# A change to a kernel

A Trainium2 kernel in Tile for eight cores. Each change is traced through the code before it is run; then its result is given, and at the end why.

## The inputs

From the reference program:

~~~python
D_MODEL = 1024
BATCH = 1
SEQ = 512
DEPTH = 2
D_MIX = D_MODEL
CA = D_MIX // 2
A_GROUPS = 8
CONV_WIDTH = 31
CB = D_MIX // 2
GB = 4
DB = CB // GB
CHUNK = 128
N_HEADS = 16
HEAD_DIM = D_MIX // N_HEADS
Q_BLOCK = 128
D_FF = 2816
N_EVEN = (DEPTH + 1) // 2
N_ODD = DEPTH // 2
EPS = 1e-6
kernel_name = "hybrid_conv_gmlp_stickbreaking_macaron"
_drawn_inputs = setup_float32
def setup_float32(seed: int = 0) -> dict:
    key = jax.random.key(0)
    ks = iter(jax.random.split(key, 32))
    f32 = jnp.float32
    def nrm(shape, fan_in):
        return jax.random.normal(next(ks), shape, f32) * (fan_in ** -0.5)
    def gain(shape):
        return 1.0 + 0.02 * jax.random.normal(next(ks), shape, f32)
    def bias(shape, s=0.02):
        return s * jax.random.normal(next(ks), shape, f32)
    return {
        "x": jax.random.normal(next(ks), (BATCH, SEQ, D_MODEL), f32),
        "g_ffn1": gain((DEPTH, D_MODEL)),
        "w_ffn1_gate": nrm((DEPTH, D_MODEL, D_FF), D_MODEL),
        "w_ffn1_up": nrm((DEPTH, D_MODEL, D_FF), D_MODEL),
        "w_ffn1_down": nrm((DEPTH, D_FF, D_MODEL), D_FF),
        "g_mix": gain((DEPTH, D_MODEL)),
        "w_in_ab": nrm((N_EVEN, D_MODEL, 2 * CA + 2 * CB), D_MODEL),
        "conv_w": nrm((N_EVEN, CONV_WIDTH, CA), CONV_WIDTH),
        "conv_b": bias((N_EVEN, CA)),
        "ln_a_g": gain((N_EVEN, CA)),
        "ln_a_b": bias((N_EVEN, CA)),
        "ln_v_g": gain((N_EVEN, GB, DB)),
        "ln_v_b": bias((N_EVEN, GB, DB)),
        "sp_w": nrm((N_EVEN, GB, CHUNK, CHUNK), CHUNK),
        "sp_b": 1.0 + bias((N_EVEN, GB, CHUNK), 0.1),
        "w_out_ab": nrm((N_EVEN, CA + CB, D_MODEL), CA + CB),
        "w_qkv": nrm((N_ODD, D_MODEL, 3 * D_MIX), D_MODEL),
        "w_o": nrm((N_ODD, D_MIX, D_MODEL), D_MIX),
        "g_ffn2": gain((DEPTH, D_MODEL)),
        "w_ffn2_gate": nrm((DEPTH, D_MODEL, D_FF), D_MODEL),
        "w_ffn2_up": nrm((DEPTH, D_MODEL, D_FF), D_MODEL),
        "w_ffn2_down": nrm((DEPTH, D_FF, D_MODEL), D_FF),
        "g_final": gain((D_MODEL,)),
    }
def setup_float32(seed=0):
    import zlib
    import numpy as np
    out = dict(_drawn_inputs(seed))
    spreads = {}
    factors = {'g_ffn1': 4.817,
     'g_mix': 2.753,
     'conv_b': 3.974,
     'ln_a_g': 7.214,
     'ln_a_b': 7.502,
     'ln_v_g': 7.275,
     'ln_v_b': 7.749,
     'g_ffn2': 6.987,
     'g_final': 2.824}
    for name, (base, spread) in spreads.items():
        noise = np.random.default_rng([zlib.crc32(name.encode()), seed]).standard_normal(out[name].shape)
        drawn = base * np.exp(spread * noise) if base else spread * noise
        out[name] = __import__('jax').numpy.asarray(drawn.astype(out[name].dtype))
    for name, factor in factors.items():
        out[name] = (out[name] * factor).astype(out[name].dtype)
    return out
def setup_inputs():
    return {k: jnp.asarray(v).astype(jnp.bfloat16) for k, v in setup_float32(0).items()}
~~~

## The kernel

This version passes the check below.

~~~python
from concourse import mybir
import concourse.bass as bass
from concourse.masks import make_identity
G = [list(range(8))]
BF = mybir.dt.bfloat16
F32 = mybir.dt.float32
ACT = mybir.ActivationFunctionType
ALU = mybir.AluOpType
AX = mybir.AxisListType
EPS = 1e-6
ALL8 = ("core_a", "core_b", "hbm")
def input_shard_spec():
    spec = {}
    for n in ("ffn1", "ffn2"):
        spec[f"w_{n}_gate"] = (None, None, ALL8)
        spec[f"w_{n}_up"] = (None, None, ALL8)
        spec[f"w_{n}_down"] = (None, ALL8, None)
    spec["conv_w"] = (None, None, ALL8)
    spec["conv_b"] = (None, ALL8)
    spec["ln_a_g"] = (None, ALL8)
    spec["ln_a_b"] = (None, ALL8)
    spec["ln_v_g"] = (None, ("core_a", "core_b"), "hbm")
    spec["ln_v_b"] = (None, ("core_a", "core_b"), "hbm")
    spec["sp_w"] = (None, ("core_a", "core_b"), None, None)
    spec["sp_b"] = (None, ("core_a", "core_b"), None)
    spec["w_o"] = (None, ALL8, None)
    return spec
def kernel(tc, ins, outs):
    nc = tc.nc
    out = outs[0]
    from contextlib import ExitStack
    ctx = ExitStack()
    with ctx:
        const = ctx.enter_context(tc.sbuf_pool(name="const", bufs=1))
        wp = ctx.enter_context(tc.sbuf_pool(name="wp", bufs=1))
        hp = ctx.enter_context(tc.sbuf_pool(name="hp", bufs=2))
        work = ctx.enter_context(tc.sbuf_pool(name="work", bufs=2))
        psm = ctx.enter_context(tc.psum_pool(name="psm", bufs=6))
        pst = ctx.enter_context(tc.psum_pool(name="pst", bufs=2))
        pid = nc.sync.partition_id()
        E_ = mybir.EngineType
        ctx.enter_context(tc.manual_schedule(engines={E_.PE, E_.Activation, E_.DVE, E_.Pool, E_.SP}))
        W = {}
        flat = {}
        queue = []
        def later(o, i):
            queue.append((o, i))
        def ffn_weights(n, l):
            t = wp.tile([128, 8704], BF, name=f"w_{n}_{l}")
            flat[n, l] = t
            g = t[:, 0:2816].rearrange("p (k f) -> p k f", k=8)
            u = t[:, 2816:5632].rearrange("p (k f) -> p k f", k=8)
            d = t[:, 5632:8704].rearrange("p (k f) -> p k f", k=3)
            W[n, l] = (g, u, d)
            gs = ins[f"w_{n}_gate"][l].rearrange("(k p) f -> p k f", p=128)
            us = ins[f"w_{n}_up"][l].rearrange("(k p) f -> p k f", p=128)
            ds_ = ins[f"w_{n}_down"][l]
            for o, i in ((g, gs), (u, us)):
                for q in range(2):
                    later(o[:, 4 * q:4 * q + 4], i[:, 4 * q:4 * q + 4])
            for q in range(3):
                w = min(128, 352 - 128 * q)
                later(d[0:w, q], ds_[128 * q:128 * q + w])
        def issue(n=1, after=None):
            for _ in range(min(n, len(queue))):
                o, i = queue.pop(0)
                dma = nc.sync.dma_start(out=o, in_=i)
                if after is not None:
                    tc.add_manual_dep(dma.ins, after.ins.name, mybir.DependencyInfo(mybir.DependencyClass.Sync, mybir.DependencyReason.DATA), reason="pace loads")
        warm = const.tile([128, 1], F32, name="warm")
        nc.vector.memset(warm[:], 0.0)
        nc.scalar.activation(warm[:], warm[:], ACT.Silu)
        vrowa = const.tile([16, 128], BF, name="vrowa")
        nc.scalar.dma_start(out=vrowa[:], in_=ins["g_ffn1"][:, :].rearrange("l (k p) -> (l k) p", p=128))
        xt = [const.tile([128, 1024], BF, name=f"xt{i}") for i in range(4)]
        def load_x(i):
            nc.sync.dma_start(out=xt[i][:], in_=ins["x"][0, i * 128:(i + 1) * 128, :])
        load_x(0)
        load_x(1)
        ffn_weights("ffn1", 0)
        issue(4)
        load_x(2)
        load_x(3)
        issue(3)
        xrow = const.tile([64, 1024], BF, name="xrow")
        vrow = const.tile([64, 128], BF, name="vrow")
        nc.vector.memset(vrow[:], 0.0)
        cbrow = const.tile([1, 64], BF, name="cbrow")
        spw = const.tile([128, 128], BF, name="spw")
        spb = const.tile([1, 128], BF, name="spb")
        lvg = const.tile([128, 64], BF, name="lvg")
        lvb = const.tile([128, 64], BF, name="lvb")
        def small_loads():
            nc.sync.dma_start(out=vrow[0:16], in_=ins["g_mix"][:, :].rearrange("l (k p) -> (l k) p", p=128))
            nc.sync.dma_start(out=vrow[16:32], in_=ins["g_ffn2"][:, :].rearrange("l (k p) -> (l k) p", p=128))
            nc.sync.dma_start(out=vrow[32:40], in_=ins["g_final"][:].rearrange("(k p) -> k p", p=128))
            nc.sync.dma_start(out=vrow[41:42, 0:64], in_=ins["ln_a_g"][:, :])
            nc.sync.dma_start(out=vrow[42:43, 0:64], in_=ins["ln_a_b"][:, :])
            nc.sync.dma_start(out=vrow[48:63, :], in_=ins["conv_w"][0, 0:30, :].rearrange("(k j) c -> k (j c)", j=2))
            nc.sync.dma_start(out=vrow[63:64, 0:64], in_=ins["conv_w"][0, 30:31, :])
            nc.sync.dma_start(out=cbrow[:], in_=ins["conv_b"][:, :])
            nc.sync.dma_start(out=spw[:], in_=ins["sp_w"][0, 0])
            nc.sync.dma_start(out=spb[:], in_=ins["sp_b"][0])
            nc.sync.dma_start(out=lvg[:], in_=ins["ln_v_g"][0].to_broadcast([128, 64]))
            nc.sync.dma_start(out=lvb[:], in_=ins["ln_v_b"][0].to_broadcast([128, 64]))
        win = wp.tile([128, 8, 320], BF, name="win")
        wi = ins["w_in_ab"][0].rearrange("(k p) f -> p k f", p=128)
        sib = nc.s_assert_within(pid + 1 - (pid % 2) * 2, 0, 7)
        for j, off in enumerate((pid * 64, pid * 64 + 512, pid * 64 + 1024, pid * 64 + 1536, sib * 64 + 1536)):
            later(win[:, :, 64 * j:64 * j + 64], wi[:, :, bass.ds(off, 64)])
        wout = wp.tile([128, 1024], BF, name="wout")
        for j in range(2):
            later(wout[64 * j:64 * j + 64], ins["w_out_ab"][0, bass.ds(pid * 64 + 512 * j, 64), :])
        ffn_weights("ffn2", 0)
        ffn_weights("ffn1", 1)
        wqkv = wp.tile([128, 8, 384], BF, name="wqkv")
        wq = ins["w_qkv"][0].rearrange("(k p) f -> p k f", p=128)
        for j in range(3):
            for q in range(2):
                later(wqkv[:, 4 * q:4 * q + 4, 128 * j:128 * j + 128], wq[:, 4 * q:4 * q + 4, bass.ds(pid * 128 + 1024 * j, 128)])
        wo = wp.tile([128, 1024], BF, name="wo")
        later(wo[:], ins["w_o"][0])
        ffn_weights("ffn2", 1)
        ones = const.tile([128, 128], BF, name="ones")
        nc.vector.memset(ones[:], 1.0)
        ident = const.tile([128, 128], BF, name="ident")
        make_identity(nc, ident[:])
        mhalf = const.tile([128, 2], F32, name="mhalf")
        nc.vector.memset(mhalf[:], -0.5)
        onesd = const.tile([128, 128], BF, name="onesd")
        nc.vector.memset(onesd[:], 1.0 / 1024.0)
        nones = const.tile([128, 128], BF, name="nones")
        nc.vector.memset(nones[:], -1.0)
        negm = const.tile([128, 128], BF, name="negm")
        nc.vector.memset(negm[:], 0.0)
        ntri = const.tile([128, 128], BF, name="ntri")
        identf = const.tile([128, 128], F32, name="identf")
        nc.vector.tensor_copy(out=identf[:], in_=ident[:])
        apad = const.tile([128, 544], BF, name="apad")
        wps_ = psm.tile([128, 128], F32, name="mm", tag="mm")
        def warm_up(n):
            for _ in range(n):
                nc.tensor.matmul(wps_[:], ones[:], ones[:], start=True, stop=True)
        warm_up(8)
        veca = const.tile([128, 16], F32, name="veca")
        vps = pst.tile([128, 16], BF, name="st", tag="st")
        nc.tensor.transpose(vps[:], vrowa[:], ident[0:16, 0:16])
        nc.vector.tensor_copy(out=veca[:], in_=vps[:])
        vec = const.tile([128, 64], F32, name="vec")
        gcol = {("ffn1", 0): veca[:, 0:8], ("ffn1", 1): veca[:, 8:16], ("mix", 0): vec[:, 0:8], ("mix", 1): vec[:, 8:16],
                ("ffn2", 0): vec[:, 16:24], ("ffn2", 1): vec[:, 24:32], "final": vec[:, 32:40]}
        lag, lab = vec[0:64, 41:42], vec[0:64, 42:43]
        dconv = const.tile([128, 16, 64], BF, name="dconv")
        wsT = const.tile([128, 128], BF, name="wsT")
        hT = [None, None]
        def first_norm(c):
            h = [hp.tile([128, 8, 4, 32], BF, name=f"h{c}{q}", tag=f"h{c}{q}") for q in range(2)]
            r = hp.tile([128, 8, 32], F32, name=f"r{c}", tag=f"r{c}")
            hT[c] = (h, r[:].rearrange("p r t -> p (r t)"))
            g = gcol["ffn1", 0]
            ss = work.tile([128, 2], F32, name=f"ss{c}", bufs=1)
            def moments(j):
                x = xt[2 * c + j]
                bst = work.tile([128, 2, 6], F32, name="bst0")
                for i in range(2):
                    nc.vector.bn_stats(out=bst[:, i, :], in_=x[:, 512 * i:512 * i + 512])
                mv = work.tile([128, 2], F32, name="bmv0")
                nc.vector.bn_aggr(out=mv[:], in_=bst[:])
                m2 = work.tile([128, 1], F32, name="m20")
                nc.vector.scalar_tensor_tensor(out=m2[:], in0=mv[:, 0:1], scalar=mv[:, 0:1], in1=mv[:, 1:2], op0=ALU.mult, op1=ALU.add)
                nc.vector.tensor_scalar_add(out=ss[:, j:j + 1], in0=m2[:], scalar1=EPS)
            if c == 0:
                sq = work.tile([128, 1024], BF, name="sqx", bufs=1)
                nc.scalar.activation(sq[:], xt[0][:], ACT.Square, accum_out=ss[:, 0:1])
            for j in range(2):
                x = xt[2 * c + j]
                for q in range(2):
                    tp = psm.tile([128, 4, 128], BF, name="mm", tag="mm")
                    for k in range(4):
                        kk = 4 * q + k
                        nc.tensor.transpose(tp[:, k, :], x[:, kk * 128:(kk + 1) * 128], ident[:])
                    if q == 0:
                        nc.vector.tensor_tensor(out=h[q][:, 4 * j:4 * j + 4], in0=tp[:].rearrange("p k (r t) -> p r k t", t=32),
                                                in1=g[:, 0:4].unsqueeze(1).unsqueeze(3).to_broadcast([128, 4, 4, 32]), op=ALU.mult)
                    else:
                        for k in range(4):
                            nc.scalar.activation(h[q][:, 4 * j:4 * j + 4, k, :], tp[:, k, :].rearrange("p (r t) -> p r t", t=32), ACT.Copy, scale=g[:, 4 + k:5 + k])
                if c == 0:
                    warm_up(5 + j * 5)
                yield
            if c == 0:
                moments(1)
                nc.vector.tensor_scalar(out=ss[:, 0:1], in0=ss[:, 0:1], scalar1=1.0 / 1024.0, scalar2=EPS, op0=ALU.mult, op1=ALU.add)
            else:
                moments(0)
                yield
                moments(1)
            nc.gpsimd.tensor_tensor(out=ss[:], in0=ss[:], in1=mhalf[:], op=ALU.pow)
            yield
            rps = pst.tile([128, 256], F32, name="st", tag="st")
            for j in range(2):
                nc.tensor.matmul(rps[:, 128 * j:128 * j + 128], ss[:, j:j + 1].to_broadcast([128, 128]), identf[:], start=(j == 0), stop=True, skip_group_check=True)
            nc.vector.tensor_copy(out=r[:].rearrange("p r t -> p (r t)"), in_=rps[:])
            yield
        xo = [const.tile([128, 8, 32], F32, name=f"xo{c}") for c in range(2)]
        def own_x():
            xps = psm.tile([128, 8, 64], BF, name="mm", tag="mm")
            for k in range(8):
                nc.tensor.transpose(xps[:, k, :], xrow[:, k * 128:(k + 1) * 128], ident[0:64, 0:64])
            for c in range(2):
                nc.vector.tensor_copy(out=xo[c][:], in_=xps[:, :, 32 * c:32 * c + 32])
            sq = work.tile([64, 1024], BF, name="sqx", bufs=1)
            ss = work.tile([64, 1], F32, name="sso", bufs=1)
            nc.scalar.activation(sq[:], xrow[:], ACT.Square, accum_out=ss[:])
            nc.vector.tensor_scalar(out=ss[:], in0=ss[:], scalar1=1.0 / 1024.0, scalar2=EPS, op0=ALU.mult, op1=ALU.add)
            nc.gpsimd.tensor_tensor(out=ss[:], in0=ss[:], in1=mhalf[0:64, 0:1], op=ALU.pow)
            own_state.append(ss)
        own_state = []
        def own_rms():
            rps = pst.tile([128, 64], F32, name="st", tag="st")
            nc.tensor.matmul(rps[:], own_state[0][:].to_broadcast([64, 128]), identf[0:64, 0:64], start=True, stop=True)
            rs = const.tile([128, 64], F32, name="ownr0")
            nc.vector.tensor_copy(out=rs[:], in_=rps[:])
            for c in range(2):
                ownr[c] = rs[:, 32 * c:32 * c + 32]
        def more_constants():
            nc.gpsimd.memset(apad[:], 0.0)
            vps = pst.tile([128, 64], BF, name="st", tag="st")
            nc.tensor.transpose(vps[:], vrow[:], ident[0:64, 0:64])
            nc.vector.tensor_copy(out=vec[:], in_=vps[:])
            id2 = const.tile([128, 64], F32, name="id2")
            nc.vector.tensor_add(out=id2[:], in0=ident[:, 0:64], in1=ident[:, 64:128])
            nc.vector.tensor_scalar_mul(out=id2[:], in0=id2[:], scalar1=0.5)
            nc.gpsimd.tensor_tensor(out=dconv[:], in0=id2[:].unsqueeze(1).to_broadcast([128, 16, 64]),
                                    in1=vec[:, 48:64].unsqueeze(2).to_broadcast([128, 16, 64]), op=ALU.mult)
            wps = pst.tile([128, 128], BF, name="st", tag="st")
            nc.tensor.transpose(wps[:], spw[:], ident[:])
            nc.vector.tensor_copy(out=wsT[:], in_=wps[:])
            nc.gpsimd.affine_select(out=wsT[:], in_=wsT[:], compare_op=ALU.is_ge, fill=0.0, base=0,
                                    pattern=[[1, 128]], channel_multiplier=-1)
            nc.gpsimd.affine_select(out=ntri[:], in_=nones[:], compare_op=ALU.is_ge, fill=0.0, base=0,
                                    pattern=[[-1, 128]], channel_multiplier=1)
            nc.gpsimd.affine_select(out=negm[:], in_=negm[:], compare_op=ALU.is_gt, fill=-30000.0, base=0,
                                    pattern=[[1, 128]], channel_multiplier=-1)
        ownr = [None, None]
        def preload(func):
            nc.scalar.activation(warm[:], warm[:], func)
        def rhs_of(h, k):
            return h[k // 4][:, :, k % 4, :]
        def norm_steps(c, stage_recv, scale, gkey, own_r, on_pe, busy_act):
            x = xo[c]
            g = gcol[gkey]
            final = gkey == "final"
            sqs = []
            state = {}
            gather = ExitStack()
            def open_gather(outs, stream):
                state["cc"] = gather.enter_context(tc.collective(replica_groups=G, shared_outs=outs, sems=len(outs), stream=stream))
            def send(i, dst, src, every):
                cc = state["cc"]
                inc = cc.remote_dma_broadcast_einops(dst, src, remote_sem=cc.sems[i], repeat="R P F -> S P R F")
                cc.wait_inc(cc.sems[i], inc, acquire=[every])
            if final:
                xgs = []
            else:
                h = [hp.tile([128, 8, 4, 32], BF, name=f"h{c}{q}", tag=f"h{c}{q}") for q in range(2)]
                r = hp.tile([128, 8, 32], F32, name=f"r{c}", tag=f"r{c}")
            def piece(q):
                if q == 0 and not final:
                    open_gather([h[0][:], h[1][:], r[:]], f"ag{c}")
                xq = x[:, 4 * q:4 * q + 4, :]
                if on_pe:
                    ps = psm.tile([128, 128], F32, name="mm", tag="mm")
                    for R in range(8):
                        nc.tensor.matmul(ps[:], ident[:], stage_recv[q][:, R, :], start=(R == 0), stop=(R == 7))
                    red = ps[:].rearrange("p (m t) -> p m t", t=32)
                else:
                    rt = work.tile([128, 4, 32], F32, name=f"red{c}")
                    nc.vector.tensor_reduce(out=rt[:].rearrange("p m t -> p (m t)"), in_=stage_recv[q][:].rearrange("p r f -> p f r"), axis=AX.X, op=ALU.add)
                    red = rt[:]
                if own_r is None:
                    nc.vector.scalar_tensor_tensor(out=xq, in0=red, scalar=scale, in1=xq, op0=ALU.mult, op1=ALU.add)
                else:
                    rr = work.tile([128, 4, 32], F32, name=f"rr{c}")
                    nc.vector.scalar_tensor_tensor(out=rr[:], in0=red, scalar=scale, in1=own_r.unsqueeze(1).to_broadcast([128, 4, 32]), op0=ALU.mult, op1=ALU.mult)
                    nc.vector.tensor_tensor(out=xq, in0=rr[:], in1=xq, op=ALU.add)
                xg = work.tile([128, 4, 32], BF, name=f"xg{c}")
                nc.vector.tensor_tensor(out=xg[:], in0=xq, in1=g[:, 4 * q:4 * q + 4].unsqueeze(2).to_broadcast([128, 4, 32]), op=ALU.mult)
                sq = work.tile([128, 4, 32], BF, name=f"sq{c}")
                if on_pe and not final:
                    nc.vector.tensor_tensor(out=sq[:], in0=xq, in1=xq, op=ALU.mult)
                else:
                    nc.scalar.activation(sq[:], xq, ACT.Square)
                sqs.append(sq)
                if final:
                    xgs.append(xg)
                    return
                send(q, h[q][:].rearrange("p r m t -> p r (m t)"), xg[:].rearrange("p m t -> p (m t)"), h[q][:])
            def stats():
                sps = pst.tile([32, 1], F32, name="st", tag="st")
                for k in range(8):
                    nc.tensor.matmul(sps[:], sqs[k // 4][:, k % 4, :], onesd[:, 0:1], start=(k == 0), stop=(k == 7))
                ms = work.tile([32, 1], F32, name=f"ms{c}")
                nc.vector.tensor_scalar_add(out=ms[:], in0=sps[:], scalar1=EPS)
                nc.gpsimd.tensor_tensor(out=ms[:], in0=ms[:], in1=mhalf[0:32, 0:1], op=ALU.pow)
                state["ms"] = ms
                if final:
                    for q in range(2):
                        rows = psm.tile([32, 512], BF, name="mm", tag="mm")
                        for k in range(4):
                            nc.tensor.transpose(rows[:, k * 128:(k + 1) * 128], xgs[q][:, k, :], ident[:])
                        state[q] = rows
            def gather_rms():
                rps = pst.tile([128, 32], F32, name="st", tag="st")
                nc.tensor.matmul(rps[:], state["ms"][:].to_broadcast([32, 128]), identf[0:32, 0:32], start=True, stop=True)
                rs = hp.tile([128, 32], F32, name=f"rsend{c}", tag=f"rsend{c}")
                if busy_act:
                    nc.vector.tensor_copy(out=rs[:], in_=rps[:])
                else:
                    nc.scalar.copy(out=rs[:], in_=rps[:])
                send(2, r[:], rs[:], r[:])
                gather.close()
                hT[c] = (h, r[:].rearrange("p r t -> p (r t)"))
                ownr[c] = rs[:]
            def gather_rows():
                every = flat[("ffn1", "ffn2")[c], 0][0:32, 0:8192].rearrange("p (q r f) -> p q r f", q=2, r=8)
                open_gather([every[:, 0], every[:, 1]], f"fin{c}")
                for q in range(2):
                    y = work.tile([32, 512], BF, name=f"y{q}")
                    if q == 0 and c == 1:
                        nc.scalar.activation(y[:], state[q][:], ACT.Copy, scale=state["ms"][:])
                    else:
                        nc.vector.tensor_scalar_mul(out=y[:], in0=state[q][:], scalar1=state["ms"][:])
                    send(q, every[:, q], y[:], every[:, q])
                gather.close()
                for q in range(2):
                    nc.sync.dma_start(out=out[0, 256 * c:256 * c + 256, 512 * q:512 * q + 512].rearrange("(r p) f -> p r f", p=32), in_=every[:, q])
            return [lambda: piece(0), lambda: piece(1), stats, gather_rows if final else gather_rms]
        def project_out(c, lhs, rhs, nk, recvs, done, dve=False):
            exchange = ExitStack()
            for q in range(2):
                recvs.append(hp.tile([128, 8, 128], BF, name=f"recv{c}{q}", tag=f"recv{c}{q}", bufs=1))
            for q in range(2):
                stage = hp.tile([128, 8, 4, 32], BF, name=f"stage{c}{q}", tag=f"stage{c}{q}", bufs=1)
                for m2 in range(2):
                    ps = psm.tile([128, 2, 256], F32, name="mm", tag="mm")
                    for k in range(nk):
                        for mm in range(2):
                            m = 4 * q + 2 * m2 + mm
                            last = nc.tensor.matmul(ps[:, mm, :], lhs(k, m), rhs(k), start=(k == 0 and mm == 0), stop=(k == nk - 1), skip_group_check=True)
                    o = stage[:, :, 2 * m2:2 * m2 + 2, :].rearrange("p s m t -> p m s t")
                    i = ps[:].rearrange("p m (s t) -> p m s t", t=32)
                    if dve == 2 or dve and m2 == 1:
                        nc.vector.tensor_copy(out=o, in_=i)
                    else:
                        nc.scalar.copy(out=o, in_=i)
                    if m2 == 0:
                        yield last
                if q == 0:
                    cc = exchange.enter_context(tc.collective(replica_groups=G, shared_outs=[t[:] for t in recvs], sems=2, stream=f"rs{c}"))
                recv = recvs[q]
                inc = cc.remote_dma_broadcast_einops(recv[:], stage[:].rearrange("p s m t -> p s (m t)"), remote_sem=cc.sems[q], rearrange="R P S F -> S P R F")
                cc.wait_inc(cc.sems[q], inc, acquire=[recv[:]])
                if q == 1:
                    exchange.close()
                    done.append(True)
                yield last
        def ffn(c, key, recvs, done):
            wg, wu, wd = W[key]
            acts = [None] * 3
            pss = {}
            sgs = {}
            def width(m):
                return 128 if m < 2 else 96
            def gate(m, ps):
                mw = width(m)
                r = hT[c][1]
                sg = work.tile([128, 256], F32, name=f"sg{c}{m}", bufs=1)
                gn = work.tile([128, 256], F32, name="gn")
                nc.vector.tensor_tensor(out=gn[0:mw], in0=ps[0:mw], in1=r[0:mw], op=ALU.mult)
                nc.scalar.activation(sg[0:mw], gn[0:mw], ACT.Silu)
                if key == ("ffn2", 1) and c == 1:
                    nc.gpsimd.tensor_tensor(out=sg[0:mw], in0=sg[0:mw], in1=r[0:mw], op=ALU.mult)
                sgs[m] = sg
            first = key == ("ffn1", 0) and c == 0
            for kind, m in (("g", 0), ("g", 1), ("g", 2), ("u", 0), ("u", 1), ("u", 2)) if first else (("g", 0), ("g", 1), ("u", 0), ("g", 2), ("u", 1), ("u", 2)):
                h, r = hT[c]
                mw = width(m)
                w = wg if kind == "g" else wu
                ps = psm.tile([128, 256], F32, name="mm", tag="mm")
                for k in range(8):
                    last = nc.tensor.matmul(ps[0:mw], w[:, k, m * 128:m * 128 + mw], rhs_of(h, k), start=(k == 0), stop=(k == 7))
                if first and m == 0 and kind == "u":
                    next(prep[0])
                    for mm in range(3):
                        gate(mm, pss[mm])
                if kind == "g" and first:
                    pss[m] = ps
                elif kind == "g":
                    gate(m, ps)
                else:
                    a = work.tile([128, 256], BF, name=f"act{c}{m}", bufs=1)
                    nc.vector.tensor_tensor(out=a[0:mw], in0=sgs[m][0:mw], in1=ps[0:mw], op=ALU.mult)
                    acts[m] = a
                yield last
            yield from project_out(c, lambda k, m: wd[0:width(k), k, m * 128:(m + 1) * 128], lambda k: acts[k][0:width(k)], 3, recvs, done)
        def token_major(ps, r, c):
            sb = work.tile([128, 256], BF, name=f"tmaj{c}")
            nc.vector.tensor_tensor(out=sb[:], in0=ps[:], in1=r, op=ALU.mult)
            tp = pst.tile([128, 2, 128], BF, name="st", tag="st")
            for j in range(2):
                nc.tensor.transpose(tp[:, j, :], sb[:, j * 128:(j + 1) * 128], ident[:])
            return tp
        def project_in(w, h):
            ps = psm.tile([128, 256], F32, name="mm", tag="mm")
            mw = w.shape[2]
            for k in range(8):
                last = nc.tensor.matmul(ps[0:mw], w[:, k, :], rhs_of(h, k), start=(k == 0), stop=(k == 7))
            return ps, last
        def conv_mixer(c, recvs, done):
            h, r = hT[c]
            c0 = 30 + 256 * c
            vg, last = project_in(win[:, :, 0:128], h)
            gn = work.tile([64, 256], F32, name="gnc")
            nc.vector.scalar_tensor_tensor(out=gn[:], in0=vg[64:128, :], scalar=0.5, in1=r[64:128], op0=ALU.mult, op1=ALU.mult)
            th = work.tile([64, 256], F32, name="th")
            nc.scalar.activation(th[:], gn[:], ACT.Tanh)
            val = work.tile([64, 256], F32, name="val")
            nc.vector.tensor_tensor(out=val[:], in0=vg[0:64, :], in1=r[0:64], op=ALU.mult)
            yield last
            vps, last = project_in(win[:, :, 192:320], h)
            yield last
            ups = psm.tile([128, 256], F32, name="mm", tag="mm")
            for k in range(8):
                last = nc.tensor.matmul(ups[64:128, :], win[:, k, 128:192], rhs_of(h, k), start=(k == 0), stop=(k == 7))
            nc.vector.scalar_tensor_tensor(out=apad[0:64, c0:c0 + 256], in0=th[:], scalar=1.0, in1=val[:], op0=ALU.add, op1=ALU.mult)
            nc.vector.scalar_tensor_tensor(out=apad[64:128, c0 - 1:c0 + 255], in0=th[:], scalar=1.0, in1=val[:], op0=ALU.add, op1=ALU.mult)
            sb = work.tile([128, 256], BF, name="tmaj")
            nc.vector.tensor_tensor(out=sb[:], in0=vps[:], in1=r, op=ALU.mult)
            yield last
            y = psm.tile([128, 2, 64], F32, name="mm", tag="mm")
            def conv(j):
                for kk in range(16):
                    t0 = 2 * kk + 256 * c + 128 * j
                    nc.tensor.matmul(y[:, j, :], apad[:, t0:t0 + 128], dconv[:, kk, :], start=(j == 0 and kk == 0), stop=False, skip_group_check=True)
                return nc.tensor.matmul(y[:, j, :], ones[0:1, :], cbrow[:], start=False, stop=True, skip_group_check=True)
            yield conv(0)
            stg = hp.tile([128, 8, 2, 6], F32, name=f"stg{c}", tag=f"stg{c}")
            gather = ExitStack()
            cc = gather.enter_context(tc.collective(replica_groups=G, shared_outs=[stg[:]], sems=1, stream=f"st{c}"))
            tp = pst.tile([128, 2, 128], BF, name="st", tag="st")
            for j in range(2):
                nc.tensor.transpose(tp[:, j, :], sb[:, j * 128:(j + 1) * 128], ident[:])
            st = work.tile([128, 2, 6], F32, name="bst")
            mv = work.tile([128, 2, 2], F32, name="bmv")
            for j in range(2):
                nc.vector.bn_stats(out=st[:, j], in_=tp[:, j, :])
            for j in range(2):
                nc.vector.bn_aggr(out=mv[:, j], in_=st[:, j])
            vr = work.tile([128, 2], F32, name="vr")
            nc.vector.tensor_scalar_add(out=vr[:], in0=mv[:, :, 1], scalar1=EPS)
            nc.gpsimd.tensor_tensor(out=vr[:], in0=vr[:], in1=mhalf[:], op=ALU.pow)
            yield last
            last = conv(1)
            sts = work.tile([128, 2, 6], F32, name="sts")
            for j in range(2):
                nc.vector.bn_stats(out=sts[:, j, :], in_=y[:, j, :])
            inc = cc.remote_dma_broadcast_einops(stg[:].rearrange("p r j s -> p r (j s)"), sts[:].rearrange("p j s -> p (j s)"), remote_sem=cc.sems[0], repeat="R P F -> S P R F")
            cc.wait_inc(cc.sems[0], inc, acquire=[stg[:]])
            gather.close()
            yield last
            mva = work.tile([128, 2, 2], F32, name="mva")
            for j in range(2):
                nc.vector.bn_aggr(out=mva[:, j], in_=stg[:, :, j, :])
            rn = work.tile([128, 2], F32, name="rn")
            nc.vector.tensor_scalar_add(out=rn[:], in0=mva[:, :, 1], scalar1=EPS)
            nc.gpsimd.tensor_tensor(out=rn[:], in0=rn[:], in1=mhalf[:], op=ALU.pow)
            yield last
            vb = work.tile([128, 2, 64], BF, name="vbf")
            for j in range(2):
                vn = work.tile([128, 64], F32, name=f"vn{j}")
                nc.vector.scalar_tensor_tensor(out=vn[:], in0=tp[:, j, 0:64], scalar=mv[:, j, 0:1], in1=lvg[:], op0=ALU.subtract, op1=ALU.mult)
                nc.vector.scalar_tensor_tensor(out=vb[:, j], in0=vn[:], scalar=vr[:, j:j + 1], in1=lvb[:], op0=ALU.mult, op1=ALU.add)
            us = work.tile([128, 256], F32, name="us")
            nc.vector.tensor_tensor(out=us[64:128], in0=ups[64:128], in1=r[64:128], op=ALU.mult)
            ab = work.tile([128, 256], BF, name=f"ab{c}", bufs=1)
            yield last
            spp = psm.tile([128, 256], F32, name="mm", tag="mm")
            for j in range(2):
                nc.tensor.matmul(spp[64:128, j * 128:(j + 1) * 128], vb[:, j], wsT[:], start=(j == 0), stop=False, skip_group_check=True)
                last = nc.tensor.matmul(spp[64:128, j * 128:(j + 1) * 128], ones[0:1, 0:64], spb[:], start=False, stop=True, skip_group_check=True)
            an = work.tile([128, 2, 64], BF, name="an")
            for j in range(2):
                nc.vector.tensor_scalar(out=an[:, j], in0=y[:, j, :], scalar1=mva[:, j, 0:1], scalar2=rn[:, j:j + 1], op0=ALU.subtract, op1=ALU.mult)
            nc.vector.tensor_tensor(out=ab[64:128], in0=us[64:128], in1=spp[64:128], op=ALU.mult)
            at = pst.tile([64, 2, 128], BF, name="st", tag="st")
            for j in range(2):
                last = nc.tensor.transpose(at[:, j, :], an[:, j], ident[:])
            nc.scalar.activation(ab[0:64], at[:].rearrange("p j t -> p (j t)"), ACT.Silu, bias=lab, scale=lag)
            yield last
            yield from project_out(c, lambda k, m: wout[:, m * 128:(m + 1) * 128], lambda k: ab[:], 1, recvs, done, dve=True)
        kT = const.tile([128, 512], BF, name="kT")
        vS = const.tile([128, 4, 128], BF, name="vS")
        def attention(c, recvs, done):
            h, r = hT[c]
            ps, last = project_in(wqkv[:, :, 128:256], h)
            nc.vector.tensor_tensor(out=kT[:, 256 * c:256 * c + 256], in0=ps[:], in1=r, op=ALU.mult)
            yield last
            qT = work.tile([128, 256], BF, name="qT")
            ps, last = project_in(wqkv[:, :, 0:128], h)
            nc.vector.scalar_tensor_tensor(out=qT[:], in0=ps[:], scalar=0.125, in1=r, op0=ALU.mult, op1=ALU.mult)
            yield last
            ps, last = project_in(wqkv[:, :, 256:384], h)
            sb = work.tile([128, 256], BF, name="tmaj")
            nc.vector.tensor_tensor(out=sb[:], in0=ps[:], in1=r, op=ALU.mult)
            yield last
            nb = 2 * c + 2
            lo = [128 if i == nb - 1 else 0 for i in range(nb)]
            sp = {}
            aa = {}
            def logits(hd, i2):
                p0 = 64 * hd
                t = psm.tile([128, 2, 256], F32, name="mm", tag="mm")
                for i in (2 * i2, 2 * i2 + 1):
                    zz = t[:, i % 2, :]
                    nc.tensor.matmul(zz[:, lo[i]:256], kT[p0:p0 + 64, i * 128:(i + 1) * 128], qT[p0:p0 + 64, lo[i]:256],
                                     start=(i % 2 == 0), stop=False, skip_group_check=True)
                    if i >= nb - 2:
                        d0 = 0 if i == nb - 2 else 128
                        nc.tensor.matmul(zz[:, d0:d0 + 128], ident[:], negm[:], start=False, stop=False, skip_group_check=True)
                return t
            for hd in range(2):
                for i2 in reversed(range(nb // 2)):
                    t = logits(hd, i2)
                    s = work.tile([128, 2, 256], BF, name=f"sp{c}{hd}{i2}", bufs=1)
                    for i in (2 * i2 + 1, 2 * i2):
                        if i == nb - 1 or i == nb - 2:
                            nc.scalar.activation(s[:, i % 2, lo[i]:256], t[:, i % 2, lo[i]:256], ACT.Softplus)
                        sp[i, hd] = s[:, i % 2, :]
                    if i2 != nb // 2 - 1:
                        nc.scalar.activation(s[:], t[:], ACT.Softplus)
                if hd == 0:
                    tp = pst.tile([128, 2, 128], BF, name="st", tag="st")
                    for j in range(2):
                        nc.tensor.transpose(tp[:, j, :], sb[:, j * 128:(j + 1) * 128], ident[:])
                    nc.vector.tensor_copy(out=vS[:, 2 * c:2 * c + 2, :], in_=tp[:])
                else:
                    if c == 1:
                        preload(ACT.Exp)
                yield last
            for hd in range(2):
                for i2 in reversed(range(nb // 2)):
                    t = logits(hd, i2)
                    a = work.tile([128, 2, 256], BF, name=f"at{c}{hd}{i2}", bufs=1)
                    for i in (2 * i2 + 1, 2 * i2):
                        for j in range(i, nb):
                            last = nc.tensor.matmul(t[:, i % 2, lo[j]:256], (ntri if j == i else nones)[:], sp[j, hd][:, lo[j]:256],
                                                    start=False, stop=(j == nb - 1), skip_group_check=True)
                    for i in (2 * i2 + 1, 2 * i2):
                        if i == nb - 1 or i == nb - 2:
                            nc.scalar.activation(a[:, i % 2, lo[i]:256], t[:, i % 2, lo[i]:256], ACT.Exp)
                        aa[i, hd] = a[:, i % 2, :]
                    if i2 != nb // 2 - 1:
                        nc.scalar.activation(a[:], t[:], ACT.Exp)
                if hd == 1 and c == 1:
                    preload(ACT.Silu)
                yield last
            ops_ = psm.tile([128, 256], F32, name="mm", tag="mm")
            for hd in range(2):
                p0 = 64 * hd
                for i in range(nb):
                    last = nc.tensor.matmul(ops_[p0:p0 + 64, lo[i]:256], vS[:, i, p0:p0 + 64], aa[i, hd][:, lo[i]:256], start=(i == 0), stop=(i == nb - 1), skip_group_check=True)
            oT = work.tile([128, 256], BF, name="oT")
            nc.vector.tensor_copy(out=oT[:], in_=ops_[:])
            yield last
            yield from project_out(c, lambda k, m: wo[:, m * 128:(m + 1) * 128], lambda k: oT[:], 1, recvs, done, dve=2 - c)
        stages = [
            (lambda c, rv, dn: ffn(c, ("ffn1", 0), rv, dn), 0.5, ("mix", 0)),
            (conv_mixer, 1.0, ("ffn2", 0)),
            (lambda c, rv, dn: ffn(c, ("ffn2", 0), rv, dn), 0.5, ("ffn1", 1)),
            (lambda c, rv, dn: ffn(c, ("ffn1", 1), rv, dn), 0.5, ("mix", 1)),
            (attention, 1.0, ("ffn2", 1)),
            (lambda c, rv, dn: ffn(c, ("ffn2", 1), rv, dn), 0.5, "final"),
        ]
        steps = [None, None]
        norms = [[], []]
        lastmm = [None]
        def half(c):
            for st, (fn, scale, gkey) in enumerate(stages):
                recvs = []
                done = []
                own = None
                it = fn(c, recvs, done)
                for last in it:
                    if own is None and st in (0, 2, 3, 5) and (st, c) != (5, 1):
                        own = ownr[c]
                    if done:
                        norms[c].extend(norm_steps(c, recvs, scale, gkey, own, (st, c) in ((0, 1), (1, 0), (1, 1), (3, 1), (4, 0), (4, 1), (5, 1)), (st, c) in ((3, 1), (4, 0))))
                    lastmm[0] = last
                    yield
        steps = [half(0), half(1)]
        def fill(n):
            ps = psm.tile([128, 128], F32, name="mm", tag="mm")
            for _ in range(n):
                nc.tensor.matmul(ps[:], ones[:], ones[:], start=True, stop=True)
        def run(script):
            for ch in script:
                if ch in "AB":
                    next(steps["AB".index(ch)])
                elif ch in "ab":
                    norms["ab".index(ch)].pop(0)()
                elif ch == "F":
                    fill(20)
                elif ch == "L":
                    issue(1, lastmm[0])
        small_loads()
        for c in range(2):
            nc.sync.dma_start(out=xrow[32 * c:32 * c + 32], in_=ins["x"][0, bass.ds(pid * 32 + 256 * c, 32), :])
        prep = [first_norm(0), first_norm(1)]
        next(prep[0])
        next(prep[0])
        next(prep[0])
        issue(11)
        run("AAAAA")
        next(prep[1])
        run("A")
        next(prep[1])
        run("A")
        next(prep[1])
        own_x()
        run("A")
        next(prep[1])
        run("A")
        next(prep[1])
        own_rms()
        more_constants()
        run("A")
        run("aBLBaBLBBLBaBaBBB")
        run("AbALbAbAbAABAABFABAAAABBBaaBaBaBABBBB")
        run("ALAbALbALAbAbAAA")
        run("aLBLBaBLBBLBaBaBBB")
        run("bLALAbALAALAbAbAAA")
        run("aLBLBaBLBBLBaBaBBB")
        preload(ACT.Softplus)
        run("ALbAbAbAbALBBBBBLAABBAAAAABaBaaaBBB")
        run("ALAbAbALAAbAbAAA")
        run("L" * len(queue))
        run("aBBaBBBBaBBBBa")
        run("bbbb")
~~~

## The check

Each version is built for the chip and then run in the instruction-level simulator with its race detector on. The run must end, and the outputs must be finite and agree with the reference within bounds. A version can fail by a data race, a semaphore race, a deadlock, NaN or inf, wrong values, a read of memory that it has not written, or a refusal by the build. The simulator fills memory that was never written with NaN and refuses most reads of bytes that still belong to an earlier tile. Tile gives a tile its slot at its first write; tiles of one tag take their slots in the order in which the code first writes them, while other ready work may be reordered; a deadlock over slots is found when the kernel is built. The race detector takes semaphore waits and drains, with what follows from them, as order. Queue order serves between TensorE's matmuls and transposes, except in the row-tile case below; on another engine it does not order a compute instruction's write after an earlier compute instruction's read, whatever the distance. It also counts as data races, when nothing orders them, two engines on one PSUM bank and 32-partition quadrant, reads included; two matmuls from different row tiles of one tiling mode into one bank and quadrant; and two Pool instructions in which different Q7 cores both read or both write the same 16 partitions, the cores being counted from each operand's start partition. A wait on an engine's compute instruction covers its earlier compute instructions. Most reads of SBUF or PSUM bytes last written under another tensor's name are refused, padding included.

## Change 1, to the kernel above

~~~diff
--- before.py
+++ after.py
@@ -159,8 +159,37 @@
             hT[c] = (h, r[:].rearrange("p r t -> p (r t)"))
             g = gcol["ffn1", 0]
             ss = work.tile([128, 2], F32, name=f"ss{c}", bufs=1)
-            def moments(j):
+            def square(j):
+                sq = work.tile([128, 1024], BF, name="sqx")
+                nc.scalar.activation(sq[:], xt[2 * c + j][:], ACT.Square, accum_out=ss[:, j:j + 1])
+            def inverse():
+                nc.vector.tensor_scalar(out=ss[:], in0=ss[:], scalar1=1.0 / 1024.0, scalar2=EPS, op0=ALU.mult, op1=ALU.add)
+                nc.gpsimd.tensor_tensor(out=ss[:], in0=ss[:], in1=mhalf[:], op=ALU.pow)
+            if c == 0:
+                square(0)
+            else:
+                square(0)
+                square(1)
+                inverse()
+                yield
+            for j in range(2):
                 x = xt[2 * c + j]
+                for q in range(2):
+                    tp = psm.tile([128, 4, 128], BF, name="mm", tag="mm")
+                    for k in range(4):
+                        kk = 4 * q + k
+                        nc.tensor.transpose(tp[:, k, :], x[:, kk * 128:(kk + 1) * 128], ident[:])
+                    if q == 0 or c == 1:
+                        nc.vector.tensor_tensor(out=h[q][:, 4 * j:4 * j + 4], in0=tp[:].rearrange("p k (r t) -> p r k t", t=32),
+                                                in1=g[:, 4 * q:4 * q + 4].unsqueeze(1).unsqueeze(3).to_broadcast([128, 4, 4, 32]), op=ALU.mult)
+                    else:
+                        for k in range(4):
+                            nc.scalar.activation(h[q][:, 4 * j:4 * j + 4, k, :], tp[:, k, :].rearrange("p (r t) -> p r t", t=32), ACT.Copy, scale=g[:, 4 + k:5 + k])
+                if c == 0:
+                    warm_up(2 + j * 3)
+            yield
+            if c == 0:
+                x = xt[1]
                 bst = work.tile([128, 2, 6], F32, name="bst0")
                 for i in range(2):
                     nc.vector.bn_stats(out=bst[:, i, :], in_=x[:, 512 * i:512 * i + 512])
@@ -168,35 +197,9 @@
                 nc.vector.bn_aggr(out=mv[:], in_=bst[:])
                 m2 = work.tile([128, 1], F32, name="m20")
                 nc.vector.scalar_tensor_tensor(out=m2[:], in0=mv[:, 0:1], scalar=mv[:, 0:1], in1=mv[:, 1:2], op0=ALU.mult, op1=ALU.add)
-                nc.vector.tensor_scalar_add(out=ss[:, j:j + 1], in0=m2[:], scalar1=EPS)
-            if c == 0:
-                sq = work.tile([128, 1024], BF, name="sqx", bufs=1)
-                nc.scalar.activation(sq[:], xt[0][:], ACT.Square, accum_out=ss[:, 0:1])
-            for j in range(2):
-                x = xt[2 * c + j]
-                for q in range(2):
-                    tp = psm.tile([128, 4, 128], BF, name="mm", tag="mm")
-                    for k in range(4):
-                        kk = 4 * q + k
-                        nc.tensor.transpose(tp[:, k, :], x[:, kk * 128:(kk + 1) * 128], ident[:])
-                    if q == 0:
-                        nc.vector.tensor_tensor(out=h[q][:, 4 * j:4 * j + 4], in0=tp[:].rearrange("p k (r t) -> p r k t", t=32),
-                                                in1=g[:, 0:4].unsqueeze(1).unsqueeze(3).to_broadcast([128, 4, 4, 32]), op=ALU.mult)
-                    else:
-                        for k in range(4):
-                            nc.scalar.activation(h[q][:, 4 * j:4 * j + 4, k, :], tp[:, k, :].rearrange("p (r t) -> p r t", t=32), ACT.Copy, scale=g[:, 4 + k:5 + k])
-                if c == 0:
-                    warm_up(5 + j * 5)
+                nc.vector.tensor_scalar_mul(out=ss[:, 1:2], in0=m2[:], scalar1=1024.0)
+                inverse()
                 yield
-            if c == 0:
-                moments(1)
-                nc.vector.tensor_scalar(out=ss[:, 0:1], in0=ss[:, 0:1], scalar1=1.0 / 1024.0, scalar2=EPS, op0=ALU.mult, op1=ALU.add)
-            else:
-                moments(0)
-                yield
-                moments(1)
-            nc.gpsimd.tensor_tensor(out=ss[:], in0=ss[:], in1=mhalf[:], op=ALU.pow)
-            yield
             rps = pst.tile([128, 256], F32, name="st", tag="st")
             for j in range(2):
                 nc.tensor.matmul(rps[:, 128 * j:128 * j + 128], ss[:, j:j + 1].to_broadcast([128, 128]), identf[:], start=(j == 0), stop=True, skip_group_check=True)
@@ -209,7 +212,7 @@
                 nc.tensor.transpose(xps[:, k, :], xrow[:, k * 128:(k + 1) * 128], ident[0:64, 0:64])
             for c in range(2):
                 nc.vector.tensor_copy(out=xo[c][:], in_=xps[:, :, 32 * c:32 * c + 32])
-            sq = work.tile([64, 1024], BF, name="sqx", bufs=1)
+            sq = work.tile([64, 1024], BF, name="sqo", bufs=1)
             ss = work.tile([64, 1], F32, name="sso", bufs=1)
             nc.scalar.activation(sq[:], xrow[:], ACT.Square, accum_out=ss[:])
             nc.vector.tensor_scalar(out=ss[:], in0=ss[:], scalar1=1.0 / 1024.0, scalar2=EPS, op0=ALU.mult, op1=ALU.add)
@@ -382,23 +385,30 @@
                 if key == ("ffn2", 1) and c == 1:
                     nc.gpsimd.tensor_tensor(out=sg[0:mw], in0=sg[0:mw], in1=r[0:mw], op=ALU.mult)
                 sgs[m] = sg
-            first = key == ("ffn1", 0) and c == 0
-            for kind, m in (("g", 0), ("g", 1), ("g", 2), ("u", 0), ("u", 1), ("u", 2)) if first else (("g", 0), ("g", 1), ("u", 0), ("g", 2), ("u", 1), ("u", 2)):
-                h, r = hT[c]
+            def mms(ps, w, m, ks):
                 mw = width(m)
-                w = wg if kind == "g" else wu
+                h = hT[c][0]
+                for k in ks:
+                    last = nc.tensor.matmul(ps[0:mw], w[:, k, m * 128:m * 128 + mw], rhs_of(h, k), start=(k == 0), stop=(k == 7))
+                return last
+            order = (("g", 0), ("g", 1), ("u", 0), ("g", 2), ("u", 1), ("u", 2))
+            if key == ("ffn1", 0) and c == 0:
+                pss = [psm.tile([128, 256], F32, name="mm", tag="mm") for m in range(3)]
+                for ks in (range(4), range(4, 8)):
+                    for m in range(3):
+                        last = mms(pss[m], wg, m, ks)
+                next(prep[0])
+                for m in range(3):
+                    gate(m, pss[m])
+                yield last
+                order = (("u", 0), ("u", 1), ("u", 2))
+            for kind, m in order:
                 ps = psm.tile([128, 256], F32, name="mm", tag="mm")
-                for k in range(8):
-                    last = nc.tensor.matmul(ps[0:mw], w[:, k, m * 128:m * 128 + mw], rhs_of(h, k), start=(k == 0), stop=(k == 7))
-                if first and m == 0 and kind == "u":
-                    next(prep[0])
-                    for mm in range(3):
-                        gate(mm, pss[mm])
-                if kind == "g" and first:
-                    pss[m] = ps
-                elif kind == "g":
+                last = mms(ps, wg if kind == "g" else wu, m, range(8))
+                if kind == "g":
                     gate(m, ps)
                 else:
+                    mw = width(m)
                     a = work.tile([128, 256], BF, name=f"act{c}{m}", bufs=1)
                     nc.vector.tensor_tensor(out=a[0:mw], in0=sgs[m][0:mw], in1=ps[0:mw], op=ALU.mult)
                     acts[m] = a
@@ -613,29 +623,26 @@
                     fill(20)
                 elif ch == "L":
                     issue(1, lastmm[0])
-        small_loads()
         for c in range(2):
             nc.sync.dma_start(out=xrow[32 * c:32 * c + 32], in_=ins["x"][0, bass.ds(pid * 32 + 256 * c, 32), :])
+        small_loads()
         prep = [first_norm(0), first_norm(1)]
         next(prep[0])
         next(prep[0])
-        next(prep[0])
         issue(11)
-        run("AAAAA")
+        run("AA")
+        next(prep[1])
+        run("AA")
         next(prep[1])
         run("A")
-        next(prep[1])
-        run("A")
-        next(prep[1])
         own_x()
         run("A")
         next(prep[1])
-        run("A")
-        next(prep[1])
         own_rms()
+        run("AA")
+        run("aB")
         more_constants()
-        run("A")
-        run("aBLBaBLBBLBaBaBBB")
+        run("LBaBLBBLBaBaBBB")
         run("AbALbAbAbAABAABFABAAAABBBaaBaBaBABBBB")
         run("ALAbALbALAbAbAAA")
         run("aLBLBaBLBBLBaBaBBB")
~~~

### Trace

1. The hunks in order.
 - `first_norm`: `moments` goes. `square(j)` (ACT, tag `sqx`, now the pool's two bufs) and `inverse()` (DVE, then Pool) come. Half 1 takes its statistics first. The half-1 q=1 evacuation moves to DVE. `warm_up` shrinks to 2 and 5. There is one yield after the transposes, so three per half.
 - `own_x`: the square's tag becomes `sqo`.
 - `ffn`: new helper `mms`; half 0 of ffn1 opens three `mm` tiles together, in two k passes.
 - Driver: `xrow` loads before `small_loads()`; fewer `next`; `own_rms()`, then `run("AA")`, `run("aB")`, then `more_constants()`, then the rest of the script.

2. Statistics of half 0. ACT writes column 0 of `ss` as the raw sum of squares through `accum_out=ss[:, j:j + 1]`. DVE writes column 1 as `m2*1024`, where m2 is mean² + var, the mean square. `inverse()` multiplies both columns by 1/1024, adds EPS, and Pool raises the result to -0.5. Column 1 gives m2 + EPS, the old value. Half 1 has both columns from `square`. Both columns are written before `inverse` reads `ss[:]`, and the engines differ, so Tile inserts the waits. The arithmetic agrees with the earlier form.

3. Yields of `prep`. For half 0, the first `next` runs through `square(0)` and the transposes to the yield; the second runs bn_stats and `inverse`; the third, inside `ffn`, runs `rps` and the copy into `r`. The driver calls two and `ffn` calls one, so `r` is written before `gate(0, pss[0])` reads `hT[c][1]`. `mms` reads only `h`, set by the first `next`.
 For half 1, the driver calls `next(prep[1])` after two A's, after four, and after six. That makes three calls, the last writing r1, and the first B comes later in `run("aB")`. No StopIteration arises.

4. PSUM slots in tag `mm` (6 slots). `wps_` takes one at the first `warm_up(8)`. Half 0 opens four transpose tiles; `wps_` is last written by `warm_up(5)` after the fourth. Then `pss` opens three: slot 6, then two of the slots of `wps_` and the `tp` tiles, as these are released (the first `tp`'s once its DVE read ends). Could PE wait on something that itself waits for PE? The holders' last accesses are earlier matmuls and DVE or ACT evacuations, none of which needs `pss`. The third `next(prep[0])` uses the `st` tag. The gates free `pss` as they read it, and the three up tiles follow. There is no cycle.
 Each `pss[m]` has its own bank, so the k passes 0–3 and 4–7, interleaved over m, keep separate accumulation groups; `start` comes only at k==0, and `first_mm` clears only its own bank, as the Trainium skill's PSUM page says of the zero region.

5. New operands. In half 1 q=1, DVE reads `tp` (PSUM, one tensor input) and `g[:, 4:8]` broadcast from SBUF, and writes `h[1][:, 4j:4j+4]`, shape [128,4,4,32]; all are legal. `g` is `veca`, already written. `sqx` gains 2 KiB and `sqo` is 2 KiB new. A rough sum is about 85 KB for `wp`, 22 for `const`, 39 for `hp` and 45 for `work`, some way under 208 KiB.

6. `xrow` ahead of `small_loads()`: both are SP loads into distinct tiles; `vrow`'s memset precedes its loads. `own_x()` reads `xrow` later. Nothing is disturbed.

7. A-step count up to `run("aB")`. The half-0 ffn1 generator yields once after the gates, three times for u, and four times in `project_out` (q=0: m2=0, end; q=1: m2=0, end), eight in all. The driver gives AA (2), AA (4), A (5), A (6), AA (8). At the eighth, `done` is set by `done.append(True)` before the final yield, so `norms[0]` receives its four steps. `own = ownr[c]` is then read, and `own_rms()` ran before A number 7, so `own` is not None. The `a` in `"aB"` therefore has something to pop: `piece(0)` of half 0, gkey `("mix", 0)`.

8. What does that `piece(0)` read? It reads `stage_recv[0]`, `x = xo[0]` (written by `own_x`), `own_r`, and `g = gcol[("mix", 0)]`, which is `vec[:, 0:8]`. The line is
 `nc.vector.tensor_tensor(out=xg[:], in0=xq, in1=g[:, 0:4].unsqueeze(2)...)`.
 Who writes `vec`? Only `nc.vector.tensor_copy(out=vec[:], in_=vps[:])` inside `more_constants()`. The tile is created at `vec = const.tile([128, 64], F32, name="vec")` with no memset or DMA. Formerly `more_constants()` came before the last A and before `run("aBLB...")`. Now the order is `run("AA")`, `run("aB")`, `more_constants()`.
 So the multiply is issued with no write of `vec` before it in the program. Tile forms a read-after-write edge only from an earlier write; the later copy becomes, at most, a write after this read. The scheduler cannot move the copy ahead, and both sit on DVE in program order.

9. Might the gains be in place some other way? `veca` holds only the two ffn1 gains, and `vrow` is the raw row form, not read here. So columns 0–3 of `vec` were never written when `xg` for half 0, m=0..3 is formed. `send(0, ...)` would then broadcast that product to all cores. The simulator holds NaN in never-written memory and refuses or flags the read itself before any output exists. Since `vec` has no slot before its first write, the refusal may even come while building, but the fault is the same unwritten read.

10. Remaining moves. The B in `"aB"` is half 1's first ffn step and needs r1 and `gcol` of ffn1 only: fine. `apad`, `dconv`, `wsT`, `ntri` and `negm` are read first by `conv_mixer` or attention, whose first A is in a later `run("AbAL...")`, after `more_constants()`: fine. `piece(1)` also follows it.

11. Weighing. The statistics, yields, PSUM slots and new operands all close. One fault is certain on every schedule: the first `a` reads `vec[:, 0:4]` before its only writer has been issued. NaN in the output would be a consequence met later than the read. The forecast is a failure through a read of memory not yet written.

Verdict before the run: it reads memory that it has not written, or goes out of bounds (chance of passing: 3 in 100).

### Result

The version read memory that it had not written, or went out of bounds.

~~~text
concourse.bass_interp.WorkerFailure: Worker process crashed during simulation: 1 (exit code 1), 3 (exit code 1), 4 (exit code 1), 5 (exit code 1), 6 (exit code 1), 7 (exit code 1)
Worker 1 raised RuntimeError: Attempt to read data for sbuf tensor vec_207 (id: 37) accessed memory that's uninitialized
(The other workers' errors are in this exception's `raised`, and on stderr.)
~~~

## Trying a fix

Steps 8 and 9 found this fault. Worker 1's `vec_207` is `vec`; its multiply in `piece(0)` comes from `run("aB")`, which the change put before `more_constants()`. A repair must write `vec` first; exchanging those calls still leaves the constants after `run("AA")`.

~~~diff
--- before.py
+++ after.py
@@ -641,6 +641,6 @@
         own_rms()
         run("AA")
+        more_constants()
         run("aB")
-        more_constants()
         run("LBaBLBBLBaBaBBB")
         run("AbALbAbAbAABAABFABAAAABBBaaBaBaBABBBB")
~~~

The copy into `vec` now precedes the first `a`, so Tile can make the multiply wait for it. The counts of A, B, a and L stay: eight A steps fill `norms[0]` beforehand. The two `st` tiles of `more_constants()` are evacuated by DVE copies that wait for no later matmul, so no slot cycle appears. What remains is a fault hidden behind the early crash, in the interleaved gate passes or the new statistics; both were traced as sound, which makes a pass likely. Chance of passing: 88 in 100.

The patched version passed the check.

The run confirms that writing `vec` before the first `a` clears the fault; it says nothing of a chip, where the patched version was not run. The patch cures it. It gives up the placing of `more_constants()` after the first `a` and `B`; the function still comes after `run("AA")`. Moving only the transpose of `vrow` and the copy into `vec` ahead of `run("aB")` is another place to mend, and would keep the rest late.

## Why change 1 failed

The checker refuses most reads of memory that was never written, this multiply's among them, and Tile can hold a reader back only for a write that comes earlier in the code. In the passing kernel `more_constants()` stood before the first `a`, which protected this multiply.

A chip would be harmed (not run): the multiply would take whatever bytes lay there as gains, and `send` would broadcast the product to all cores.

The trace in hindsight. The forecast was right. Steps 7 and 8 decided it, and the recount of the `A` steps agrees (2, 4, 5, 6, 8). Step 9 allowed for a refusal while building; it came in the simulation.

Step 4's count of slots holds: the second warm-up, `warm_up(2 + j * 3)` with j=1, follows the fourth transpose tile, so `wps_` and four transpose tiles hold five slots and the sixth is free.

Step 2's "the engines differ" misses column 1 of half 0, which DVE both writes and reads in `inverse()`; the order there does not rest on different engines. Step 5's 45 KB for `work` is low: its tiles as printed come to about 54 KiB, and the sum still stays under 208 KiB. Step 7 places the read of `own` at the eighth step, but the loop takes it at `A` number 7, the first after `own_rms()`; the value is the same.

The pass of the patched version settles the doubts on slots, space and yields.

To carry over. When a driver script of step letters is reordered around a set-up function, list every tile that the function writes, those it only completes (such as `negm`) included, and find the first letter or call that reads each; the write must stand in the code before that reader.
